# A change to a kernel

A Trainium2 kernel in raw Bass. Each change is traced through the code before it is run; then its result is given, and at the end why.

## The inputs

From the reference program:

~~~python
D_MODEL = 2048
BATCH = 1
SEQ = 1024
DEPTH = 1
DEC_BATCH = 1
DEC_SEQ = 64
PAST_LEN = 256
CHUNK = 64
E_POOL = 1024
N_POOL_GROUPS = 4
POOL_GROUP = E_POOL // N_POOL_GROUPS
POOL_WINDOWS = (2, 4, 8, 16)
POOL_BUF = max(POOL_WINDOWS) - 1
E_CONV = 1024
CONV_WIDTH = 3
CONV_BUF = CONV_WIDTH - 1
SPLIT_SIZES = (E_POOL, E_POOL, E_CONV, E_CONV, E_CONV, E_CONV, D_MODEL, D_MODEL)
IN_COLS = sum(SPLIT_SIZES)
SPLIT_IDX = tuple(int(i) for i in np.cumsum(SPLIT_SIZES)[:-1])
EPS = 1e-6
kernel_name = 'hybrid_pool_shortconv_gated_stream_step'
_drawn_inputs = setup_inputs
def setup_inputs(seed: int = 0) -> dict:
    key = jax.random.key(seed)
    ks = jax.random.split(key, 14)
    f32 = jnp.float32
    return {
        'x_prompt': jax.random.normal(ks[0], (BATCH, SEQ, D_MODEL), f32),
        'x_sample': jax.random.normal(ks[1], (DEC_BATCH, DEC_SEQ, D_MODEL), f32),
        'state_pool': jax.random.normal(ks[2], (DEPTH, DEC_BATCH, POOL_BUF, E_POOL), f32),
        'state_conv': jax.random.normal(ks[3], (DEPTH, DEC_BATCH, CONV_BUF, E_CONV), f32),
        'norm_g': 1.0 + 0.02 * jax.random.normal(ks[4], (DEPTH, D_MODEL), f32),
        'w_in': jax.random.normal(ks[5], (DEPTH, D_MODEL, IN_COLS), f32) * D_MODEL ** -0.5,
        'b_gate': 0.02 * jax.random.normal(ks[6], (DEPTH, 2 * D_MODEL), f32),
        'w_pool_mix': jax.random.normal(ks[7], (DEPTH, N_POOL_GROUPS, POOL_GROUP, POOL_GROUP), f32) * POOL_GROUP ** -0.5,
        'pool_scale': 1.0 + 0.02 * jax.random.normal(ks[8], (DEPTH, E_POOL), f32),
        'w_conv': jax.random.normal(ks[9], (DEPTH, CONV_WIDTH, E_CONV), f32) * CONV_WIDTH ** -0.5,
        'w_proj_pool': jax.random.normal(ks[10], (DEPTH, E_POOL, D_MODEL), f32) * E_POOL ** -0.5,
        'w_proj_conv': jax.random.normal(ks[11], (DEPTH, E_CONV, D_MODEL), f32) * E_CONV ** -0.5,
        'w_out': jax.random.normal(ks[12], (DEPTH, D_MODEL, D_MODEL), f32) * D_MODEL ** -0.5,
        'final_norm_g': 1.0 + 0.02 * jax.random.normal(ks[13], (D_MODEL,), f32),
    }
def setup_inputs(seed=0):
    import zlib
    import numpy as np
    out = dict(_drawn_inputs(seed))
    spreads = {}
    factors = {}
    for name, (base, spread) in spreads.items():
        noise = np.random.default_rng([zlib.crc32(name.encode()), seed]).standard_normal(out[name].shape)
        drawn = base * np.exp(spread * noise) if base else spread * noise
        out[name] = __import__('jax').numpy.asarray(drawn.astype(out[name].dtype))
    for name, factor in factors.items():
        out[name] = (out[name] * factor).astype(out[name].dtype)
    return out
~~~

## The kernel

This version passes the check below. Parts that the changes do not touch are left out, as marked.

~~~python
from contextlib import ExitStack
import concourse.bass as bass
from concourse import mybir
F32 = mybir.dt.float32
F32R = mybir.dt.float32r
ALU = mybir.AluOpType
ACT = mybir.ActivationFunctionType
P = 128
EPS = 1e-6
WINDOWS = (2, 4, 8, 16)
def bass_hybrid_stream_step(nc, x_prompt, x_sample, state_pool, state_conv, norm_g, w_in, b_gate,
                            w_pool_mix, pool_scale, w_conv, w_proj_pool, w_proj_conv, w_out,
# ... lines 13 to 16 left out
    E = w_proj_pool.shape[1]
# ... lines 18 to 20 left out
    GROUP = w_pool_mix.shape[2]
    HALO = POOL_BUF + CONV_BUF
    TOK = SEQ + DEC
    TH = TOK // 2
    HC = TH // 2
    TT = -(-TOK // P)
    KD = D // P
    KE = E // P
    KQ = 4
    NG = E // GROUP
    R = 4
# ... lines 32 to 36 left out
    NQ = 7
    TARGET = ((0, 0), (1, 1), (0, 1), (0, 1), (1, 1), (0, 0), (1, 0))
    XA, ZA, V, BG, CG, ZB, GA = (k * NG for k in range(7))
    GB = GA + 2 * NG
    ORDER, KIND = [], []
# ... lines 42 to 51 left out
    H0, H1, YA, YB, M0, M1 = range(6)
    SIZES = (NIN, NIN, NOUT, NOUT)
    FIRST = [sum(SIZES[:ph]) for ph in range(5)]
    NP = FIRST[4]
    CONV0 = 4 * NG
    GB0 = 8 * NG
# ... lines 58 to 61 left out
    NC = 2
    SLOT0 = NC * NQ - 4 * NC
    CLASSIC = ((0, 0), (1, 0), (2, 1), (3, 1), (0, 2), (1, 2), (2, 3), (3, 3))
    COUPLED = [FIRST[ph + 1] - 2 for ph in (H0, H1, YA, YB)]
    TURN = ((0, 0), (0, 1), (0, 2), (1, 0), (0, 3), (1, 1), (0, 4), (1, 2), (0, 5), (1, 3), (0, 6), (1, 4), (1, 5),
            (1, 6))
    TURN0 = ((0, 1), (0, 0), (1, 0), (0, 2), *TURN[4:])
# ... lines 69 to 71 left out
    QUAD0 = 6
    QUADS = range(QUAD0, COUPLED[H0], 2)
    L0, L1, L2, L3, L4, L5, L6 = range(NQ, 2 * NQ)
# ... lines 75 to 79 left out
    FIRST_LINK_TURN = ((0, 0), (0, L1), (0, 1), (0, L0), (0, 2), (0, 3), (0, L2), (0, 4), (0, L3), (1, 0), (0, L5),
                       (0, L4), (1, 2), (0, L6), (1, 4), (1, 1))
    LAST_LINK_TURN = ((0, 0), (0, L1), (0, 1), (0, L0), (0, 2), (0, Q0), (0, Q1), (0, L2), (0, Q2), (0, Q3), (0, 4),
# ... lines 83 to 101 stand in the diff
    NS = n_slots
    SLOT = {e: s for s, e in AT_SLOT.items()}
    def in_quad(g):
# ... lines 105 to 110 stand in the diff
        return LINKS[0] - 1 <= g <= LINKS[-1]
    def pair_of(s):
        return AT_SLOT[s] if s in AT_SLOT else divmod(s, NQ)
    def done_of(s):
        if s >= NC * NQ:
            return 8 * NC + s - NC * NQ + 1
        g, i = divmod(s - SLOT0, 4)
        return 8 * g + 4 + i + 1
    def split_of_slot(n):
        return n - SLOT0 + 1
    def sums_of(g, q):
        return SUM_COUNT[g, q]
# ... lines 123 to 127 left out
        elif a in LINKS:
# ... lines 129 to 132 left out
    def has_own_sum(n):
        return AT_SLOT[n][1] % NQ in (1, 2, 3, 4) and AT_SLOT[n] not in MOVED_SUMS
    SUM_COUNT, SUM_HOME = {}, {}
    ring_at = 0
# ... lines 137 to 144 stand in the diff
        if a in LINKS:
            SUM_HOME |= {(a, Q1): 0, (a, Q2): 0, (a, Q3): 2, (a, Q4): 2}
    RAW_BEFORE = {m: m - 3 for m in range(3, 2 * NP)}
# ... lines 148 to 152 left out
    RAW_BEFORE[2 * QUAD0 + 3] = 2 * QUAD0 - 1
    for a in QUADS:
        RAW_BEFORE[2 * a + 2] = 2 * a
# ... lines 156 to 161 stand in the diff
    RAW_X, RAW_Y = 3, 4
    RAW_TILE, RAW_COUNT = {}, {}
    for m in range(2 * NP):
# ... lines 165 to 167 left out
    def operands_of(ph, o):
        return NQ * (ph - 1) + o + 1
    ACT_Q = (0, 1, 2, 6)
    act_count, dve_count = {}, {}
# ... lines 172 to 190 left out
    def ring(g):
        ph = phase(g)
        if ph in (H0, H1):
            return (g - (ph == H1)) % 3
        return (g - FIRST[ph] + 1) % 2
# ... lines 196 to 209 left out
    with ExitStack() as ctx:
        def sem(name):
            return ctx.enter_context(nc.semaphore(name))
        def tile(name, shape, dt=F32):
            return ctx.enter_context(nc.sbuf_tensor(name, [P, *shape], dt))
        OPS_B = NQ * KQ * 2 * TH * 4
        PB_B = 2 * TOK * 4
        XE_N = POOL_BUF + SEQ + POOL_BUF + DEC
        U_N = CONV_BUF + SEQ + CONV_BUF + DEC
        XE_B = -(-2 * XE_N * 4 // 32) * 32
# ... lines 220 to 223 left out
        DS0 = WS0 + XE_B
# ... lines 225 to 233 left out
        def at(name, offset, shape, dt=F32):
            n = 4
            for k in shape:
                n *= k
            assert offset + n <= ARENA, name
            return nc.alloc_sbuf_tensor_at(name, [P, *shape], dt, offset=base + offset)
        ops = at("ops", 0, [NQ, KQ, 2, TH], F32R)
        ops_raw = [at(f"ops_raw{q}", q * KQ * 2 * TH * 4, [KQ, 2, TH]) for q in range(NQ)]
        pb = [at(f"pb{k}", PB0 + k * PB_B, [2, TOK]) for k in range(3)]
# ... lines 243 to 257 left out
        waiting = {ph: {o: at(f"waiting{ph}_{o}", WS0, [KQ, TH]) for o in (0, 6)} for ph in (H1, YA, YB)}
        T2_AT = ((DS0, DS0 + DS_B, WS0), (WS0 + DS_B, XE0, XE0 + DS_B))
        t2 = [[at(f"t2_{c}{i}", o, [2, 2, HC], F32R) for i, o in enumerate(T2_AT[c % 2])] for c in (0, 1, 2)]
# ... lines 261 to 266 stand in the diff
        xn = [at(f"xn{t}", place * OP_B + t0 * D * 4, [D])
              for t, (place, t0) in enumerate(((0, 0), (0, 1), (5, 0), (5, 1), (6, 0), (3, 0), (3, 1), (1, 0), (1, 1)))]
        h1raw = at("h1raw", 2 * OP_B, [3, KQ, TOK])
# ... lines 270 to 325 left out
        opq = {ph: nc.dram_tensor(f"opq{ph}", (P, 8, KQ, TH if ph < M0 else AH), F32, kind="Internal").ap()
               for ph in (H1, YA, YB, M0, M1)}
# ... lines 328 to 333 stand in the diff
        flat = [b[:, :, :].rearrange("p b n -> p (b n)") for b in ps]
        def in_couple(g):
            return g in COUPLED or g - 1 in COUPLED
        def bank(s):
            g, q = pair_of(s)
            if in_quad(g):
                x = (first_of(g) - QUAD0) // 2 % 2
                if q >= 2 * NQ:
# ... lines 342 to 347 stand in the diff
                other = third = 2 + g % 2
            if g - 1 in STARTS:
                chain = 3
            k = third if q in (1, 3) else other if q == 5 else chain
            if g < NC:
                k = (s - SLOT0) % 2
            return k
        def link_half(q):
            return 1 if q in (Q1, Q3, Q5) else 0
        def psum(s):
            q = pair_of(s)[1]
            if q >= 2 * NQ:
                return ps[2][:, link_half(q), 0:HC]
            return ps[bank(s)][:, :, 0:HC]
        def out_tile(g):
            return pb_first if g == 0 else pb_second if g == 1 else pb[ring(g)]
        def target(s):
            g, q = pair_of(s)
            c, th = TARGET[q]
            if g < NC:
                g, i = divmod(s - SLOT0, 4)
                th, c = divmod(i, 2)
            return out_tile(g)[:, c, th * TH:(th + 1) * TH].rearrange("p (b n) -> p b n", n=HC)
        def quad_target(s):
            a, q = AT_SLOT[s]
            b, half = TARGET[q - NQ]
            return out_tile(a + b)[:, :, half * HC:(half + 1) * HC]
# ... lines 375 to 379 left out
        def bank_halves(s):
            q = pair_of(s)[1]
            return [(2, link_half(q))] if q >= 2 * NQ else [(bank(s), 0), (bank(s), 1)]
        BANK_BEFORE, last_on = {}, {}
# ... lines 384 to 389 stand in the diff
        def b_block(c, j, k):
            return ops[:, SPLIT_OPS[c], 2 * j:2 * j + 2, :, k * HC:(k + 1) * HC]
        V_B, V_S, V_W = 0, 2 * KD, 2 * KD + KE
# ... lines 393 to 397 left out
        def per_channel(c):
            return vec[:, c:c + 1]
        def f32(a):
            return a.bitcast(F32)
# ... lines 402 to 421 left out
        h1_stored = sem("h1_stored")
        t_made = sem("t_made")
# ... lines 424 to 429 stand in the diff
        t2_kept = sem("t2_kept")
        b01_kept = sem("b01_kept")
        t4_landed = sem("t4_landed")
        b01_landed = sem("b01_landed")
        raw_landed = [sem(f"raw_landed{k}") for k in range(5)]
        s_made = sem("s_made")
        w_hi = sem("w_hi")
        w_lo = sem("w_lo")
        product_done = sem("product_done")
        act_drained = sem("act_drained")
        dve_drained = sem("dve_drained")
        ops_hi = sem("ops_hi")
        ops_lo = sem("ops_lo")
# ... lines 443 to 448 left out
        pb_landed = [sem(f"pb_landed{k}") for k in range(3)]
# ... lines 450 to 459 left out
        mix_done = sem("mix_done")
        za_sigmoid = sem("za_sigmoid")
        za_gated = sem("za_gated")
        ya_made = sem("ya_made")
# ... lines 464 to 471 left out
        gate_made = sem("gate_made")
# ... lines 473 to 576 left out
        block = ctx.enter_context(nc.Block())
# ... lines 578 to 589 left out
        for ph in (H1, YA, YB):
            b = COUPLED[ph - 1] + 1
            for o in range(NQ):
                s = BASE[b - 1] + {0: 1, 6: 7}[o] if o in waiting[ph] else SLOT[b, o] + 1
                LOADED.setdefault(s, []).append((ph, o))
        MERGED_AT = {}
        for g in range(FIRST[YA], NP - 1):
# ... lines 597 to 599 left out
                both = a + 9, a + 11
            elif in_couple(g):
# ... lines 602 to 609 stand in the diff
                STORED_AT[SLOT[a + 2, Q5] + 2] = a + 1
            else:
# ... lines 612 to 614 left out
        QUAD_LOADS = {BASE[QUAD0 - 1] + 4: (2 * QUAD0 + 3,)}
        for a in QUADS:
# ... lines 617 to 620 left out
            elif a + 2 in QUADS:
                at_slots = ((5, 2 * a + 2), (11, 2 * a + 4), (13, 2 * a + 7), (16, 2 * a + 5))
            else:
# ... lines 624 to 629 stand in the diff
        T2_AT_SLOT = {}
        for c in (0, 1):
            for k, o in enumerate(T2_OFF[c]):
# ... lines 633 to 635 left out
        PIECE_STEPS = (L1, L2, L4)
        PIECES = [(a, q) for a in QUADS[1:] for q in PIECE_STEPS]
# ... lines 638 to 663 left out
        USES = 8
# ... lines 665 to 726 left out
        FIRST_SUMS = ((T1, B12, B11), (T2, B22, T1), (T3, B22, B12), (T4, B21, T2))
# ... lines 728 to 739 left out
        landed_after, n_landed = {}, [0, 0, 0]
# ... lines 741 to 746 left out
        def wait_product_drained(eng, s):
            if s in act_count:
                eng.wait_ge(act_drained, act_count[s])
            if s in dve_count:
                eng.wait_ge(dve_drained, dve_count[s])
# ... lines 752 to 767 left out
        def _(sp):
            def load_weights(m):
                if m >= 2 * NP:
                    return
                if RAW_TILE[m] == RAW_X:
# ... lines 773 to 775 left out
                    if ph == H1:
                        sp.wait_ge(yb_made, 2 * NG)
                    if ph in (YA, YB):
                        wait_x_split(sp, ph - 1)
                elif RAW_TILE[m] == RAW_Y:
                    sp.wait_ge(product_done, done_of(SLOT[QUADS[-1], Q1]))
                elif m >= 3:
                    before = RAW_BEFORE[m]
                    g, h = divmod(before, 2)
                    if g < NC:
# ... lines 786 to 791 stand in the diff
                            sp.wait_ge(w_lo, split_of_slot(SLOT[g, L5]))
                        else:
                            sp.wait_ge(w_lo, split_of_slot(SLOT[g - 1, L6]))
                    elif in_quad(g):
                        if g in QUADS:
                            sp.wait_ge(w_lo, split_of_slot(SLOT[g, L5]))
                        else:
                            sp.wait_ge(w_lo, split_of_slot(SLOT[g - 1, L6]))
                            sp.wait_ge(s_made, sums_of(g, 3))
                    else:
                        sp.wait_ge(w_lo, split_of_slot(SLOT[g, 6]))
                sp.dma_start(raw_pair(m), weights_of(m // 2, m % 2)).then_inc(raw_landed[RAW_TILE[m]], 16)
            def load_pieces(a, q):
                n = PIECES.index((a, q))
                if n == 0:
                    sp.wait_ge(product_done, done_of(SLOT[QUAD0, L4]))
                    sp.wait_ge(pieces_stored, 96)
# ... lines 809 to 814 stand in the diff
                kind, i = (KIND[j - 3], (j - 3 - CONV0) // 4) if j >= 3 else (None, 0)
                if j < 3:
                    sp.wait_ge(pb_stored[ring(g)], stored_after[g - 4])
                elif kind == "xa":
                    sp.wait_ge(dve_drained, dve_count[SLOT[before, 6]])
# ... lines 820 to 926 left out
            for s in range(NC * NQ, NS):
# ... lines 928 to 934 left out
                if s == BASE[QUAD0]:
                    sp.wait_ge(product_done, done_of(SLOT[QUAD0 - 1, 6]))
                    sp.wait_ge(b01_kept, 48)
                    sp.wait_ge(t2_kept, 32)
                    for c in (0, 1):
# ... lines 940 to 945 stand in the diff
                    sp.dma_start(f32(b01(2)), kept_t[2]).then_inc(t4_third_landed, 16)
                if s == SLOT[QUADS[-1], Q6] + 1:
                    sp.wait_ge(product_done, done_of(SLOT[QUADS[-1], Q6]))
                    sp.dma_start(f32(b01(2)), kept_b[2]).then_inc(b01_third_landed, 16)
                if s == SLOT[QUADS[-1], L6] + 1:
# ... lines 951 to 957 stand in the diff
                if q == 0:
                    if ph == H1 and j < CONV0 and j % 4 == 1:
# ... lines 960 to 963 left out
                if r is not None and r >= 2:
                    i, c = NOUT - 1, {10: 0, 12: 1}.get(r, -1)
                if ph in (YA, YB) and 0 <= c < 2:
# ... lines 967 to 973 stand in the diff
                for e in LOADED.get(s, ()):
                    load_operand(*e)
# ... lines 976 to 978 left out
                if r == 4:
                    sp.wait_ge(product_done, done_of(SLOT[NP - 1, 0]))
                    load_t(0)
                if r == 6:
                    sp.wait_ge(product_done, done_of(SLOT[NP - 1, 1]))
# ... lines 984 to 1056 left out
        def _(pool):
# ... lines 1058 to 1169 left out
            for s in range(NC * NQ, NS):
# ... lines 1171 to 1181 left out
                    if ph == YA and j == 3:
                        store_states()
                if q == 4 and ph == H1 and CONV0 < j <= GB0 and (j - CONV0) % 4 == 0:
# ... lines 1185 to 1190 stand in the diff
                        pool.dma_start(kept_b[c], f32(b01(c))).then_inc(b01_kept, 16)
                for c in (0, 1):
                    for i in range(3):
                        if (c, 9 + i) in T2_AT_SLOT.get(s, ()):
                            pool.wait_ge(t2_made[c], 10 + i)
                            pool.dma_start(kept_p[i, :, c], f32(t2[c][i][:, :, :, :])).then_inc(pieces_stored, 16)
                for c in (0, 1, 2):
                    if (c, 7) in T2_AT_SLOT.get(s, ()):
                        pool.wait_ge(t2_made[c], 8)
                        pool.dma_start(kept_t[c], f32(t2[c][2][:, :, :, :])).then_inc(t2_kept, 16)
# ... lines 1201 to 1219 left out
        def _(pe):
            def terms(b, w_slot, operand, weights, halves, fresh):
                for w, half in ((hi, 0), (hi, 1), (lo, 0)):
                    if w is lo:
                        pe.wait_ge(w_lo, weights)
                    elif half == 0:
                        pe.wait_ge(w_hi, weights)
                    if w is hi and halves is not None:
                        pe.wait_ge((halves[0], halves[1])[half], halves[2])
                    for kt in range(KQ):
                        for c in (0, 1):
                            mm = nc.tensor.matmul(ps[b][:, c, 0:HC], w[:, w_slot, kt * P:(kt + 1) * P],
                                                  operand[:, kt, half, c * HC:(c + 1) * HC],
                                                  start=fresh and kt == 0 and w is hi and half == 0,
                                                  stop=kt == KQ - 1 and w is lo, skip_group_check=not fresh)
                mm.then_inc(product_done, 1)
# ... lines 1236 to 1265 left out
                      i in (0, 1, 4, 5))
            def quad_product(s):
                a, q = AT_SLOT[s]
# ... lines 1269 to 1275 stand in the diff
                        pe.wait_ge(t2_made[c], T2_STEPS - {L1: 2, L2: 1, L4: 0}[q])
                if (a, q) == (QUAD0, L6):
                    pe.wait_ge(t4_landed, 32)
                b = bank(s)
                for w, half in ((hi, 0), (hi, 1), (lo, 0)):
                    if w is lo:
                        pe.wait_ge(w_lo, split_of_slot(s))
                    elif half == 0:
                        pe.wait_ge(w_hi, split_of_slot(s))
# ... lines 1285 to 1291 stand in the diff
                                                  operand[:, kt, half, :],
                                                  start=i in (0, 1, 5) and kt == 0 and w is hi and half == 0,
                                                  stop=kt == 1 and w is lo, skip_group_check=i not in (0, 1, 5))
                mm.then_inc(product_done, 1)
            def link_product(s):
                a, q = AT_SLOT[s]
                i = q - 2 * NQ
                for before in BANK_BEFORE[s]:
                    wait_product_drained(pe, before)
# ... lines 1301 to 1314 left out
                mm.then_inc(product_done, 1)
            def product(s):
                g, q = AT_SLOT[s]
                ph, j = phase(g), g - FIRST[phase(g)]
                if ph == H0 and g > NC:
                    for before in BANK_BEFORE[s]:
                        wait_product_drained(pe, before)
                    if (g, q) == (QUADS[-1] + 1, 3):
# ... lines 1323 to 1328 stand in the diff
                if g == NC and q in (0, 1, 5):
                    if q == 0:
                        wait_product_drained(pe, NC * NQ - 2)
# ... lines 1332 to 1498 left out
        def _(act):
# ... lines 1500 to 1510 left out
            def quad_drain(s):
# ... lines 1512 to 1526 left out
                elif (g, q) == (a + 1, 0):
                    dst, src = target(s)[:, 0, :], psum(s)[:, 0, :]
# ... lines 1529 to 1534 stand in the diff
                    nc.scalar.copy(t2[c][i][:, :, 0, :], t2_raw[c][i][:, :, 1, :]).then_inc(t2_hi[c], 1)
            def drain(s):
# ... lines 1537 to 1847 left out
            for s in range(NC * NQ, NS):
                g, q = AT_SLOT[s]
                ph, j = phase(g), g - FIRST[phase(g)]
                drain(s - 1)
                split_hi(s + R - 1)
# ... lines 1853 to 1858 stand in the diff
                    input_sigmoid(INPUT_DONE[s], 1)
                if ph == H1:
                    input_post(j, q)
                if ph == YA and j == 2 and q == 4:
                    act.wait_ge(states_turned, 1)
                    nc.scalar.copy(so[0:2 * HALO, :], flat[3][0:2 * HALO, 0:E]).then_inc(states_copied, 1)
# ... lines 1865 to 1887 left out
        def _(dve):
# ... lines 1889 to 1894 left out
            def quad_weight_sum(a, q):
# ... lines 1896 to 1901 left out
                elif q == L3:
                    dve.wait_ge(s_made, sums_of(a, L2))
                    one, other, op = quad_block(a, 0, 1), quad_sum(a, L2), ALU.subtract
                else:
                    one, other, op = quad_block(a, 0, 0), quad_block(a, 1, 0), ALU.subtract
                nc.vector.tensor_tensor(quad_sum(a, q), one, other, op).then_inc(s_made, 1)
            def link_weight_sum(a, q):
                dve.wait_ge(s_made, sums_of(a, {Q1: 3, Q2: Q1, Q3: Q2, Q4: 3}[q]))
                if q == Q1:
                    one, other, op = link_block(a, 0), link_block(a, 1), ALU.add
                elif q == Q2:
                    one, other, op = link_sum(a, Q1), link_block(a - 1, 0), ALU.subtract
                elif q == Q3:
                    one, other, op = link_block(a - 1, 1), link_sum(a, Q2), ALU.subtract
                else:
                    one, other, op = link_block(a - 1, 0), link_block(a, 0), ALU.subtract
                nc.vector.tensor_tensor(link_sum(a, q), one, other, op).then_inc(s_made, 1)
            def weight_sum(n):
# ... lines 1920 to 1923 left out
                for e in LATER_SUMS.get(n, ()):
                    one_weight_sum(*e)
# ... lines 1926 to 1932 stand in the diff
                    read |= {(a, Q3): (a, 2), (a, 4): (a, Q3), (a, Q4): (a, 4)} if a == LINKS[-1] else                         {(a, 4): (a, 2), (a, Q3): (a, 4), (a, Q4): (a, Q3)}
                    if a - 2 in LINKS:
                        read[a, 3] = a - 2, Q6
                else:
                    read = {(a, L2): (a, L1), (a, L3): (a, L2), (a, L4): (a, L3), (a, 3): (a, 1), (a, 4): (a, 2),
                            (b, 1): (a, 3), (b, 2): (a, 4), (b, 4): (a, L4)}
                if (g, q) in read:
                    dve.wait_ge(w_lo, split_of_slot(SLOT[read[g, q]]))
                if (g, q) == (b, 1) and a in LINKS:
                    dve.wait_ge(s_made, sums_of(a, Q3))
# ... lines 1943 to 1949 stand in the diff
                if SUM_COUNT[g, q] == 4:
                    dve.wait_ge(w_lo, split_of_slot(NC * NQ + 1))
# ... lines 1952 to 1962 left out
                elif q == 2:
                    dve.wait_ge(s_made, sums_of(g, 1))
                    a, b, op = sb_of(g, 1), raw_block(g, 0, 0), ALU.subtract
                elif q == 3:
                    dve.wait_ge(s_made, sums_of(g, 2))
                    a, b, op = raw_block(g, 0, 1), sb_of(g, 2), ALU.subtract
# ... lines 1969 to 1974 stand in the diff
                b = a + 1
                after_act = {(a, 2): (a, 1), (a, 3): (a, 2), (a, L0): (a, 0), (a, L2): (a, 0), (a, 4): (a, L2),
# ... lines 1977 to 1997 left out
                each = nc.vector.tensor_tensor(own, own, src, ALU.add)
# ... lines 1999 to 2030 left out
            def t2_step(c, k):
# ... lines 2032 to 2034 left out
                def whole(block):
                    return f32(block[:, :, 0, :]), f32(block[:, :, 1, :])
# ... lines 2037 to 2057 left out
                if k == 2:
                    dst, one, other, op = t1, spare_a, t1, ALU.subtract
                if k == 3:
                    dst, (one, other), op = spare_b, whole(b_block(c, 1, 1)), ALU.add
                if k == 4:
                    dst, one, other, op = t_2, spare_b, t1, ALU.subtract
                if k == 5:
                    dst, (one, other), op = t3, whole(b_block(c, 1, 0)), ALU.add
                if k == 6:
                    dst, one, other, op = t3, t3, t_2, ALU.subtract
                if k == 8:
                    dst, one, other, op = t3, spare_b, spare_a, ALU.subtract
                if k == 7 or k >= 9:
                    i = 2 if k == 7 else k - 9
                    dst, one, other, op = t2[c][i][:, :, 1, :], t2_raw[c][i][:, :, 1, :], f32(t2[c][i][:, :, 0, :]), \
                        ALU.subtract
                nc.vector.tensor_tensor(dst, one, other, op).then_inc(t2_made[c], 1)
# ... lines 2075 to 2080 stand in the diff
                    return
                if in_quad(g):
                    quad_drain(s)
                    return
                c, th = TARGET[q]
                if is_partial(g):
                    if q == 0 and is_kept(g - 1):
                        dve.wait_ge(act_drained, act_count[SLOT[g - 1, 6]])
                        dve.wait_ge(dve_drained, dve_count[SLOT[g - 1, 5]])
# ... lines 2090 to 2096 left out
                if phase(g) == H1 and KIND[g - FIRST[H1]] == "xa" and q >= 3:
                    b = bank(s)
                    src = pb[ring(g)]
                    for k, b0, n in ((0, 0, HC), (1, 0, HC)) if th == 0 else \
# ... lines 2101 to 2103 left out
                        each = nc.vector.tensor_tensor(xe[:, c, e0:e0 + n], ps[b][:, k, b0:b0 + n],
# ... lines 2105 to 2566 left out
            for s in range(NC * NQ, NS):
# ... lines 2568 to 2570 left out
                if s in SPLIT and SPLIT[s][1] == NQ - 1:
                    operand_lo(*SPLIT[s])
                split_lo(s + R - 1)
# ... lines 2574 to 2579 stand in the diff
                    block_sums(SUMS_AT[s], (0, 1))
                if s - 1 in SUMS_AT:
                    block_sums(SUMS_AT[s - 1], (2, 3))
# ... lines 2583 to 2624 left out
~~~

## The check

Each version is built for the chip and then run in the instruction-level simulator with its race detector on. The run must end, and the outputs must be finite and agree with the reference within bounds. A version can fail by a data race, a semaphore race, a deadlock, NaN or inf, wrong values, a read of memory that it has not written, or a refusal by the build. The simulator fills memory that was never written with NaN and refuses most reads of bytes that still belong to an earlier tile.

## Change 1, to the kernel above

~~~diff
--- before.py
+++ after.py
@@ -83,19 +83,22 @@
                       (0, Q4), (0, Q5), (0, L3), (0, Q6), (1, 0), (0, L5), (0, L4), (1, 2), (1, 1), (0, L6), (1, 4),
                       (1, 3))
     LINKS = QUADS[2:]
+    GATE_QUADS = range(FIRST[H1] + GB0 + 2, COUPLED[H1], 2)
+    GATE_TURN = ((0, 0), (0, L0), (0, 1), (0, L1), (0, 2), (0, 3), (0, 4), (0, L2), (0, L3), (1, 0), (0, L5), (1, 1),
+                 (0, L4), (1, 2), (0, L6), (1, 3), (1, 4))
     QUAD_TURNS = {a: QUAD_TURN if a == QUAD0 else FIRST_LINK_TURN if a == QUAD0 + 2 else
                   LAST_LINK_TURN if a == QUADS[-1] else LINK_TURN for a in QUADS}
     assert (COUPLED[H0] - QUAD0) % 2 == 0
     AT_SLOT, BASE = {}, {}
     n_slots = NC * NQ
     for g in range(NC, NP):
-        if g - 1 in COUPLED or g - 1 in QUADS:
+        if g - 1 in COUPLED or g - 1 in QUADS or g - 1 in GATE_QUADS:
             continue
         if g - 1 in STARTS:
             BASE[g] = BASE[g - 1] + NQ
             continue
         BASE[g] = n_slots
-        for b, q in QUAD_TURNS[g] if g in QUADS else TURN0 if g == COUPLED[H0] else TURN if g in COUPLED else \
+        for b, q in GATE_TURN if g in GATE_QUADS else QUAD_TURNS[g] if g in QUADS else TURN0 if g == COUPLED[H0] else TURN if g in COUPLED else \
                 START_TURN if g in STARTS else ((0, q) for q in range(NQ)):
             AT_SLOT[n_slots] = (g + b, q)
             n_slots += 1
@@ -105,6 +108,8 @@
         return QUAD0 <= g < COUPLED[H0]
     def first_of(g):
         return g - (g - QUAD0) % 2
+    def in_gate_quad(g):
+        return GATE_QUADS[0] <= g < COUPLED[H1]
     def in_late_quad(g):
         return in_quad(g) and first_of(g) > QUAD0
     def is_linked(g):
@@ -137,8 +142,11 @@
     for s in range(NC * NQ, NS):
         for e in ([AT_SLOT[s]] if has_own_sum(s) else []) + LATER_SUMS.get(s, []):
             SUM_HOME[e] = ring_at % 3
-            ring_at = 2 if in_late_quad(e[0]) else ring_at + 1
+            ring_at = 2 if in_late_quad(e[0]) else 0 if in_gate_quad(e[0]) else ring_at + 1
             SUM_COUNT[e] = len(SUM_COUNT) + 1
+    for a in GATE_QUADS:
+        SUM_HOME |= {(a, 1): 0, (a, L1): 1, (a, 2): 2, (a, 3): 0, (a, 4): 2, (a, L2): 1, (a, L3): 1, (a, L4): 1,
+                     (a + 1, 1): 0, (a + 1, 2): 2, (a + 1, 3): 0, (a + 1, 4): 2}
     for a in QUADS[1:]:
         SUM_HOME |= {(a, 1): 0, (a, 2): 2, (a, 4): 2, (a + 1, 1): 0, (a + 1, 2): 2, (a + 1, 4): 1, (a + 1, 3): 3,
                      (a, 3): 4 if a in LINKS else 0, (a, L1): 1, (a, L2): 1, (a, L3): 1, (a, L4): 1}
@@ -156,6 +164,12 @@
         RAW_BEFORE[2 * a + 4] = 2 * a + 1
         RAW_BEFORE[2 * a + 5] = 2 * a + (2 if a == QUAD0 else 3)
         RAW_BEFORE[2 * a + (7 if a + 2 in QUADS else 6)] = 2 * a + (3 if a == QUAD0 else 2)
+    RAW_BEFORE[2 * GATE_QUADS[0] + 3] = 2 * GATE_QUADS[0] - 1
+    for a in GATE_QUADS:
+        RAW_BEFORE[2 * a + 2] = 2 * a
+        RAW_BEFORE[2 * a + 4] = 2 * a + 1
+        RAW_BEFORE[2 * a + 5] = 2 * a + 3
+        RAW_BEFORE[2 * a + (7 if a + 2 in GATE_QUADS else 6)] = 2 * a + 2
     COUPLE_H1 = 2 * COUPLED[H0] + 1
     del RAW_BEFORE[COUPLE_H1]
     RAW_BEFORE[COUPLE_H1 + 5] = COUPLE_H1 - 2
@@ -261,6 +275,8 @@
         t2_raw = [[at(f"t2_raw{c}{i}", o, [2, 2, HC]) for i, o in enumerate(T2_AT[c % 2])] for c in (0, 1, 2)]
         ta = at("ta", XE0, [2, 2, 2, HC], F32R)
         s3 = at("s3", WS0 + DS_B, [2, KQ * P])
+        tg = at("tg", DS0, [2, 2, 2, HC], F32R)
+        tg_raw = at("tg_raw", DS0, [2, 2, 2, HC])
         raw_y = at("raw_y", DS0, [2 * KQ * P])
         raw_x = {ph: at(f"raw_x{ph}", XE0, [2 * KQ * P]) for ph in (H0, H1, YA, YB)}
         OP_B = KQ * 2 * TH * 4
@@ -328,6 +344,9 @@
         raw_b = nc.dram_tensor("raw_b", (P, KD, DEC), F32, kind="Internal").ap()
         kept_b = nc.dram_tensor("kept_b", (3, P, 2, 2, HC), F32, kind="Internal").ap()
         kept_t = nc.dram_tensor("kept_t", (3, P, 2, 2, HC), F32, kind="Internal").ap()
+        kept_hb = nc.dram_tensor("kept_hb", (2, P, 2, 2, HC), F32, kind="Internal").ap()
+        kept_ht = nc.dram_tensor("kept_ht", (2, P, 2, 2, HC), F32, kind="Internal").ap()
+        kept_hp = nc.dram_tensor("kept_hp", (3, P, 2, 2, 2, HC), F32, kind="Internal").ap()
         kept_p = nc.dram_tensor("kept_p", (3, P, 2, 2, 2, HC), F32, kind="Internal").ap()
         low = nc.dram_tensor("low", (2, NQ, P, KQ, AH), F32, kind="Internal").ap()
         ps = [ctx.enter_context(nc.psum_tensor(f"ps{b}", [P, 2, 512], F32)) for b in range(4)]
@@ -342,6 +361,9 @@
                     return 2
                 if in_late_quad(g) and g != first_of(g) and not is_linked(g) and q in (1, 3):
                     return 1 - x
+                return {0: x, 2: x, 4: x, 1: 2, 3: 2, L0: 3, L2: 3, L4: 3, L6: 3, L1: 1 - x, L3: 1 - x, L5: 1 - x}[q]
+            if in_gate_quad(g):
+                x = (first_of(g) - GATE_QUADS[0]) // 2 % 2
                 return {0: x, 2: x, 4: x, 1: 2, 3: 2, L0: 3, L2: 3, L4: 3, L6: 3, L1: 1 - x, L3: 1 - x, L5: 1 - x}[q]
             chain, other, third = g % 2, 1 - g % 2, 2
             if in_couple(g):
@@ -384,6 +406,10 @@
         for s in range(NC * NQ, SLOT[COUPLED[H0] + 1, 6] + 1):
             BANK_BEFORE[s] = sorted({last_on[k] for k in bank_halves(s) if k in last_on})
             last_on |= {k: s for k in bank_halves(s)}
+        last_on = {}
+        for s in range(SLOT[GATE_QUADS[0] - 2, 0], SLOT[COUPLED[H1] + 1, 6] + 1):
+            BANK_BEFORE[s] = sorted({last_on[k] for k in bank_halves(s) if k in last_on})
+            last_on |= {k: s for k in bank_halves(s)}
         SPLIT_OPS = (5, 6, 3)
         def b01(c):
             return ops[:, SPLIT_OPS[c], 0:2, :, HC:TH]
@@ -424,6 +450,8 @@
         t2_made = [sem(f"t2_made{c}") for c in range(3)]
         t2_hi = [sem(f"t2_hi{c}") for c in range(3)]
         pieces_stored = sem("pieces_stored")
+        th_made = sem("th_made")
+        th_hi = sem("th_hi")
         ta_landed = sem("ta_landed")
         t4_third_landed = sem("t4_third_landed")
         b01_third_landed = sem("b01_third_landed")
@@ -602,8 +630,12 @@
                 both = a + 13, a + 15
             for c in range(2):
                 MERGED_AT[both[c]] = (g, c)
-        INPUT_DONE = {SLOT[g, 6] + 1: g - FIRST[H1] for g in range(FIRST[H1], FIRST[YA])}
-        STORED_AT = {SLOT[g, 6] + 1: g for g in range(NC, NP - 2) if not in_quad(g)}
+        INPUT_DONE = {SLOT[g, 6] + 1: g - FIRST[H1] for g in range(FIRST[H1], FIRST[YA]) if not in_gate_quad(g)}
+        STORED_AT = {SLOT[g, 6] + 1: g for g in range(NC, NP - 2) if not in_quad(g) and not in_gate_quad(g)}
+        GATES_AT = {}
+        for a in GATE_QUADS:
+            GATES_AT |= {BASE[a] + 12: a, SLOT[a + 1, 4] + 2: a + 1}
+            STORED_AT |= {BASE[a] + 13: a, SLOT[a + 1, 4] + 3: a + 1}
         for a in QUADS:
             STORED_AT[SLOT[a, Q6 if a in LINKS else L5] + 2] = a
             if a + 2 in LINKS:
@@ -624,6 +656,27 @@
                 at_slots = ((7, 2 * a + 2), (9, 2 * a + 5), (16, 2 * a + 4), (17, 2 * a + 6), (20, 2 * a + 7))
             for k, m in at_slots:
                 QUAD_LOADS[BASE[a] + k] = (m,)
+        for a in GATE_QUADS:
+            for k, m in ((3, 2 * a + 2), (9, 2 * a + 4), (12, 2 * a + 5), (13, 2 * a + (7 if a + 2 in GATE_QUADS else 6))):
+                QUAD_LOADS[BASE[a] + k] = (m,)
+        QUAD_LOADS[BASE[GATE_QUADS[0] - 1] + 4] = (2 * GATE_QUADS[0] + 3,)
+        GATE_STEPS = (L1, L2, L4)
+        GATE_PIECES = [(a, q) for a in GATE_QUADS for q in GATE_STEPS]
+        GATE_PIECE_AT = {}
+        for a, q in GATE_PIECES:
+            if q != L1:
+                GATE_PIECE_AT[SLOT[a, L1 if q == L2 else L2] + 1] = (a, q)
+            else:
+                GATE_PIECE_AT[BASE[GATE_QUADS[0] - 1] + 3 if a == GATE_QUADS[0] else SLOT[a - 2, L4] + 2] = (a, q)
+        TH_AT = BASE[FIRST[H1] + CONV0 + 2]
+        TH_STEP_AT, TH_ROUND_AT, TH_STORE_AT = {}, {}, {}
+        for c in (0, 1):
+            for k, o in enumerate((0, 1, 2, 3, 4, 5, 7, 12, 13, 14, 17, 19)):
+                TH_STEP_AT[TH_AT + 26 * c + o] = (c, k)
+            for k, o in enumerate((6, 11, 16, 18)):
+                TH_ROUND_AT[TH_AT + 26 * c + o] = (c, k)
+            for k, o in enumerate((8, 13, 18, 20)):
+                TH_STORE_AT[TH_AT + 26 * c + o] = (c, k)
         T2_STEPS = 12
         t2_at = BASE[NC]
         T2_OFF = ((11, 13, 14, 15, 18, 20, 21, 22, 25, 26, 27, 28), (21, 21, 22, 22, 23, 23, 24, 25, 28, 29, 30, 32))
@@ -786,6 +839,13 @@
                         sp.wait_ge(w_lo, 4 * g + 2 * h + 2)
                     elif h == 0:
                         sp.wait_ge(s_made, sums_of(g, 4))
+                    elif in_gate_quad(g):
+                        if g in GATE_QUADS:
+                            sp.wait_ge(s_made, sums_of(g, L4))
+                            sp.wait_ge(w_lo, split_of_slot(SLOT[g, L5]))
+                        else:
+                            sp.wait_ge(s_made, sums_of(g, 3))
+                            sp.wait_ge(w_lo, split_of_slot(SLOT[g - 1, L6]))
                     elif in_late_quad(g):
                         if g in QUADS:
                             sp.wait_ge(s_made, sums_of(g, L4))
@@ -809,6 +869,13 @@
                 else:
                     sp.wait_ge(product_done, done_of(SLOT[PIECES[n - 1]]))
                 sp.dma_start(f32(ta[:, :, :, :, :]), kept_p[PIECE_STEPS.index(q)]).then_inc(ta_landed, 16)
+            def load_gate_pieces(a, q):
+                n = GATE_PIECES.index((a, q))
+                if n == 0:
+                    sp.wait_ge(pieces_stored, 96 + 128)
+                else:
+                    sp.wait_ge(product_done, done_of(SLOT[GATE_PIECES[n - 1]]))
+                sp.dma_start(f32(tg[:, :, :, :, :]), kept_hp[GATE_STEPS.index(q)]).then_inc(ta_landed, 16)
             def load_partial(g):
                 j = position(g)
                 before = g - 3
@@ -940,6 +1007,17 @@
                         sp.dma_start(f32(b01(c)), kept_t[c]).then_inc(t4_landed, 16)
                 if s in PIECE_AT:
                     load_pieces(*PIECE_AT[s])
+                if s in GATE_PIECE_AT:
+                    load_gate_pieces(*GATE_PIECE_AT[s])
+                if s == BASE[GATE_QUADS[0]] + 2:
+                    sp.wait_ge(product_done, done_of(SLOT[GATE_QUADS[0] - 1, 6]))
+                    sp.wait_ge(b01_kept, 48 + 32)
+                    for c in (0, 1):
+                        sp.dma_start(f32(b01(c)), kept_ht[c]).then_inc(t4_landed, 16)
+                if s == SLOT[GATE_QUADS[-1], L6] + 1:
+                    sp.wait_ge(product_done, done_of(SLOT[GATE_QUADS[-1], L6]))
+                    for c in (0, 1):
+                        sp.dma_start(f32(b01(c)), kept_hb[c]).then_inc(b01_landed, 16)
                 if s == BASE[LINKS[0]] + 3:
                     sp.wait_ge(product_done, done_of(SLOT[QUAD0 + 2, 3]))
                     sp.wait_ge(t2_kept, 48)
@@ -951,7 +1029,7 @@
                     sp.wait_ge(product_done, done_of(SLOT[QUADS[-1], L6]))
                     for c in (0, 1):
                         sp.dma_start(f32(b01(c)), kept_b[c]).then_inc(b01_landed, 16)
-                if q == 0 and r is None and not in_quad(g):
+                if q == 0 and r is None and not in_quad(g) and not in_gate_quad(g):
                     load_weights(2 * g + 3)
                 if r in (3, 8, 9):
                     load_weights(2 * a + {3: 4, 8: 5, 9: 6}[r])
@@ -967,7 +1045,7 @@
                     load_gate((ph - YA) * NOUT + i, c)
                     if ph == YB:
                         load_first_branch(i, c)
-                if q == 4 and r is None and not in_quad(g) and g + 1 != QUAD0:
+                if q == 4 and r is None and not in_quad(g) and not in_gate_quad(g) and g + 1 not in (QUAD0, GATE_QUADS[0]):
                     load_weights(2 * g + 4)
                     if g + 1 in COUPLED:
                         load_weights(2 * g + 5)
@@ -1185,6 +1263,15 @@
                     store_pair(g - 1)
                 if s - 1 in SUMS_AT and ph == H0:
                     store_sums(SUMS_AT[s - 1])
+                if s == TH_AT:
+                    pool.wait_ge(ops_lo, operands_of(H1, 6))
+                    for c in (0, 1):
+                        pool.dma_start(kept_hb[c], f32(b01(c))).then_inc(b01_kept, 16)
+                if s in TH_STORE_AT:
+                    c, k = TH_STORE_AT[s]
+                    pool.wait_ge(th_made, T2_STEPS * c + (7, 8, 11, 12)[k])
+                    dst = (kept_hp[2, :, c], kept_hp[0, :, c], kept_ht[c], kept_hp[1, :, c])[k]
+                    pool.dma_start(dst, f32(tg[:, 0 if k == 3 else 1, :, :, :])).then_inc(pieces_stored, 16)
                 if s == BASE[QUAD0 - 1]:
                     pool.wait_ge(first_lo, NF)
                     for c in (0, 1, 2):
@@ -1269,7 +1356,13 @@
                 i = q - NQ
                 for before in BANK_BEFORE[s]:
                     wait_product_drained(pe, before)
-                if a > QUAD0 and q in PIECE_STEPS:
+                if a in GATE_QUADS and q in GATE_STEPS:
+                    pe.wait_ge(ta_landed, 16 * (len(PIECES) + GATE_PIECES.index((a, q)) + 1))
+                if (a, q) == (GATE_QUADS[0], L0):
+                    pe.wait_ge(ya_made, 4 * NG)
+                if (a, q) == (GATE_QUADS[0], L6):
+                    pe.wait_ge(t4_landed, 32 + 32)
+                if a in QUADS[1:] and q in PIECE_STEPS:
                     pe.wait_ge(ta_landed, 16 * PIECES.index((a, q)) + 16)
                 if a == QUAD0 and q in (L1, L2, L4):
                     for c in (0, 1):
@@ -1285,7 +1378,7 @@
                     for kt in range(2):
                         for c in (0, 1):
                             k = 2 * kt + c
-                            t = t2[c] if a == QUAD0 else [ta[:, c, :, :, :]] * 3
+                            t = t2[c] if a == QUAD0 else [(tg if a in GATE_QUADS else ta)[:, c, :, :, :]] * 3
                             operand = (b_block(c, 0, 0), t[0], t[1], b_block(c, 1, 1), t[2],
                                        b_block(c, 1, 0), b01(c))[i]
                             mm = nc.tensor.matmul(ps[b][:, c, 0:HC], w[:, s % R, k * P:(k + 1) * P],
@@ -1323,6 +1416,13 @@
                         pe.wait_ge(b01_third_landed, 16)
                     if (g, q) == (COUPLED[H0], 5):
                         pe.wait_ge(b01_landed, 32)
+                    terms(bank(s), s % R, ops[:, q], split_of_slot(s), None, q in (0, 1, 5))
+                    return
+                if GATE_QUADS[0] <= g < FIRST[YA]:
+                    for before in BANK_BEFORE[s]:
+                        wait_product_drained(pe, before)
+                    if (g, q) == (COUPLED[H1], 5):
+                        pe.wait_ge(b01_landed, 32 + 32)
                     terms(bank(s), s % R, ops[:, q], split_of_slot(s), None, q in (0, 1, 5))
                     return
                 after_couple = g - 2 in COUPLED
@@ -1529,6 +1629,19 @@
                 else:
                     dst, src = target(s), psum(s)
                 nc.scalar.copy(dst, src).then_inc(act_drained, 1)
+            def th_round(c, k):
+                act.wait_ge(th_made, T2_STEPS * c + (6, 7, 10, 11)[k])
+                if k in (1, 2):
+                    act.wait_ge(pieces_stored, 96 + 64 * c + 16 * k)
+                piece = 0 if k == 3 else 1
+                src = (tg_raw[:, 1, :, 1, :], tg_raw[:, 0, :, 0, :], tg_raw[:, 0, :, 0, :], tg_raw[:, 0, :, 1, :])[k]
+                nc.scalar.copy(tg[:, piece, :, 0, :], src).then_inc(th_hi, 1)
+            def gate_sigmoid(g):
+                for c in range(2):
+                    i = 2 * (ORDER[g - FIRST[H1]] - GA) + c
+                    act.wait_ge(dve_drained, dve_count[SLOT[(g, L5) if g in GATE_QUADS else (g, 4)]])
+                    own = pb[ring(g)][:, c, :]
+                    nc.scalar.activation(own, own, ACT.Sigmoid, bias=per_channel(V_B + i)).then_inc(gate_made, 1)
             def t2_round(c, k):
                 for i in (2,) if k == 7 else (0, 1, 2):
                     act.wait_ge(t2_made[c], 7 if k == 7 else 9)
@@ -1853,6 +1966,10 @@
                 for c, k in T2_AT_SLOT.get(s, ()):
                     if k in (7, 9):
                         t2_round(c, k)
+                if s in TH_ROUND_AT:
+                    th_round(*TH_ROUND_AT[s])
+                if s in GATES_AT:
+                    gate_sigmoid(GATES_AT[s])
                 if ph == H1 and q == 6:
                     input_sigmoid(j, 0)
                 if s in INPUT_DONE:
@@ -1926,7 +2043,12 @@
             def wait_sum_read(g, q):
                 a = first_of(g)
                 b = a + 1
-                if a in LINKS:
+                if a in GATE_QUADS:
+                    read = {(a, 1): (a - 1, 3), (a, 2): (a - 1, 4), (a, L2): (a, L1), (a, L3): (a, L2), (a, L4): (a, L3),
+                            (a, 3): (a, 1), (a, 4): (a, 2), (b, 1): (a, 3), (b, 2): (a, 4), (b, 3): (b, 1),
+                            (b, 4): (b, 2)}
+                    read[a, L1] = (a - 2, L4) if a - 2 in GATE_QUADS else (a - 1, 4)
+                elif a in LINKS:
                     read = {(a, L2): (a, L1), (a, L3): (a, L2), (a, L4): (a, L3), (a, Q1): (a, 1), (a, Q2): (a, Q1),
                             (b, 1): (a, Q2), (b, 2): (a, Q4), (b, 3): (a, Q5), (b, 4): (a, L4),
                             (a, 1): (a - 1, 1), (a, 2): (a - 1, 2), (a, L1): (a - 1, 4)}
@@ -1943,7 +2065,7 @@
                 if (g, q) == (a, 2) and a in LINKS:
                     dve.wait_ge(s_made, sums_of(a - 1, 3))
             def one_weight_sum(g, q):
-                if in_late_quad(g):
+                if in_late_quad(g) or in_gate_quad(g):
                     wait_sum_read(g, q)
                 if SUM_COUNT[g, q] == 1:
                     dve.wait_ge(x_turned, len(TURNS))
@@ -1969,6 +2091,51 @@
                 else:
                     a, b, op = raw_block(g, 0, 0), raw_block(g, 1, 0), ALU.subtract
                 nc.vector.tensor_tensor(sb_of(g, q), a, b, op).then_inc(s_made, 1)
+            def gate_quad_drain(s):
+                g, q = AT_SLOT[s]
+                a = first_of(g)
+                b = a + 1
+                after = {(a, L0): [(a, 0)], (a, L2): [(a, 0), (a, 4)], (a, 3): [(a, 2)], (a, 4): [(a, 1), (a, L0)],
+                         (a, L3): [(a, L2)], (a, L5): [(a, 4), (a, L0)], (b, 0): [(a, L1)], (a, L4): [(b, 0)],
+                         (a, L6): [(b, 0)], (b, 3): [(b, 2)], (b, 4): [(b, 1), (a, L6), (a, L4)]}
+                if s == BASE[a]:
+                    dve.wait_ge(pb_landed[ring(a)], landed_after[a])
+                if q == L1:
+                    dve.wait_ge(pb_landed[ring(b)], landed_after[b])
+                for e in after.get((g, q), ()):
+                    dve.wait_ge(dve_drained, dve_count[SLOT[e]])
+                dve.wait_ge(product_done, done_of(s))
+                own = quad_target(s) if q >= NQ else target(s)
+                each = nc.vector.tensor_tensor(own, own, psum(s), ALU.add)
+                if q == 4:
+                    own = out_tile(g)[:, 1, 0:TH].rearrange("p (b n) -> p b n", n=HC)
+                    each = nc.vector.tensor_tensor(own, own, psum(s), ALU.add)
+                each.then_inc(dve_drained, 1)
+            def th_step(c, k):
+                p0, p1 = tg_raw[:, 0, :, 0, :], tg_raw[:, 0, :, 1, :]
+                q0, q1 = tg_raw[:, 1, :, 0, :], tg_raw[:, 1, :, 1, :]
+                def whole(block):
+                    return f32(block[:, :, 0, :]), f32(block[:, :, 1, :]), ALU.add
+                n = T2_STEPS * c
+                if k == 0:
+                    if c == 0:
+                        dve.wait_ge(mix_done, 4 * NG)
+                    else:
+                        dve.wait_ge(pieces_stored, 96 + 64)
+                if k in (2, 4, 5, 8, 9):
+                    dve.wait_ge(th_made, n + k)
+                if k in (6, 7, 10, 11):
+                    dve.wait_ge(th_hi, 4 * c + (6, 7, 10, 11).index(k) + 1)
+                dst, one, other, op = {
+                    0: lambda: (q0, *whole(b01(c))), 1: lambda: (p0, *whole(b_block(c, 0, 0))),
+                    2: lambda: (p0, q0, p0, ALU.subtract), 3: lambda: (q1, *whole(b_block(c, 1, 1))),
+                    4: lambda: (p1, q1, p0, ALU.subtract), 5: lambda: (q1, q1, q0, ALU.subtract),
+                    6: lambda: (tg[:, 1, :, 1, :], q1, f32(tg[:, 1, :, 0, :]), ALU.subtract),
+                    7: lambda: (tg[:, 1, :, 1, :], p0, f32(tg[:, 1, :, 0, :]), ALU.subtract),
+                    8: lambda: (p0, *whole(b_block(c, 1, 0))), 9: lambda: (p0, p0, p1, ALU.subtract),
+                    10: lambda: (tg[:, 1, :, 1, :], p0, f32(tg[:, 1, :, 0, :]), ALU.subtract),
+                    11: lambda: (tg[:, 0, :, 1, :], p1, f32(tg[:, 0, :, 0, :]), ALU.subtract)}[k]()
+                nc.vector.tensor_tensor(dst, one, other, op).then_inc(th_made, 1)
             def late_quad_drain(s):
                 g, q = AT_SLOT[s]
                 a = first_of(g)
@@ -2075,6 +2242,9 @@
             def drain(s):
                 g, q = pair_of(s)
                 if s not in dve_count:
+                    return
+                if in_gate_quad(g):
+                    gate_quad_drain(s)
                     return
                 if in_late_quad(g):
                     late_quad_drain(s)
@@ -2574,6 +2744,8 @@
                 weight_sum(s + R)
                 for e in T2_AT_SLOT.get(s, ()):
                     t2_step(*e)
+                if s in TH_STEP_AT:
+                    th_step(*TH_STEP_AT[s])
                 if ph == H1:
                     input_post(j, q)
                 if s in SUMS_AT:
~~~

### Trace

1. The diff, hunk by hunk.
- GATE_QUADS and GATE_TURN: slot layout (AT_SLOT, BASE, SLOT) for pairs late in H1.
- in_gate_quad; SUM_HOME for gate sums.
- RAW_BEFORE for gate weight tiles.
- tg and tg_raw at DS0.
- DRAM kept_hb, kept_ht, kept_hp.
- bank() for gate quads; BANK_BEFORE over a second range.
- Semaphores th_made, th_hi.
- INPUT_DONE, STORED_AT, GATES_AT.
- QUAD_LOADS, GATE_PIECE_AT and the TH_* schedules.
- SP: release waits in load_weights, load_gate_pieces, b01 reloads, and two conditions that switch off the ordinary weight loads.
- Pool: stores of kept_hb and of the pieces.
- PE: waits, tg operand, an H1 tail branch.
- ACT: th_round, gate_sigmoid. DVE: sum waits, gate_quad_drain, th_step.

2. Numbers. NG = 4, so GB0 = 32. H1 starts at 40 (E = 1024, forty 256-column groups), so COUPLED[H0] = 38, COUPLED[H1] = 78 and GATE_QUADS = range(74, 78, 2) = 74, 76. The pairs are (74,75) and (76,77), then the couple (78,79). GATE_TURN has 17 entries: offsets 0 (0,0), 1 L0, 2 (0,1), 3 L1, 4 (0,2), 5 (0,3), 6 (0,4), 7 L2, 8 L3, 9 (1,0), 10 L5, 11 (1,1), 12 L4, 13 (1,2), 14 L6, 15 (1,3), 16 (1,4). There is no q 5 or 6, and the INPUT_DONE and STORED_AT comprehensions skip these groups, so no missing SLOT key arises there.

3. Sum homes. Does a new sum overwrite one not yet split? Sum n is issued at s = n-4, after split_lo(n-1). (a,3) at offset 5 waits for the split of (a,1) at 2; (a,4) at 6 for 4; L2 at 7 for 3; L3 at 8 for 7; L4 at 12 for 8; (b,1) at 11 for 5; (b,2) at 13 for 6; (b,3) at 15 for 11; (b,4) at 16 for 13. Every awaited split is at most n-1, so none of these waits is circular. `read[a, L1]` covers home 1 with (a-2, L4) for 76. The homes held by 73 depend partly on left-out lines; with four sums per group from ring_at 2 after the late quads they come out 1, 2, 0, 1, which fits (73,3) for home 0 and (73,4) for home 1.

4. The th chain. For c = 0, th_made runs 1..12. Round 0 waits 6, step 6 waits th_hi 1, and step 6 raises th_made to 7, which store 0 awaits. Round 1 waits 7 and pieces_stored 112. Step 7 gives 8, and store 1 follows. Round 2 waits 10 and 128; step 10 gives 11, store 2. Round 3 waits 11; step 11 gives 12, store 3. For c = 1 step 0 waits 96 + 64 = 160, exactly four stores. Total is 96 + 128, which load_gate_pieces(n = 0) awaits. TH_AT is BASE[58]; the last store is at +46, inside group 64, well before BASE[73] + 3. This sequence is consistent, and each Pool store that reads tg is complete before its bytes are rewritten because the wait is on the DMA's full count.

5. Raw tile releases. 151 follows 147, 150 follows 148, 152 follows 149, 153 follows 151, 155 follows 150, 154 follows 152, 156 follows 153, 157 follows 155, 158 follows 154: one successor each. Load 152 (offset 9) awaits sum (74,L4), issued at s = 8, and the split of L5, s = 7. Load 153 (offset 12) awaits sum (75,3), s = 11, and split L6, s = 11. Load 155 (offset 13) awaits sum (75,4), s = 12. None of these stalls for ever.

6. Which loads are issued? The old rule gives 2g+3 at q = 0 and 2g+4 at q = 4, with, nested under the latter, `if g + 1 in COUPLED:` / `load_weights(2 * g + 5)`. For g = 73, q = 0 issues 149; q = 4 is excluded by `g + 1 not in (QUAD0, GATE_QUADS[0])`. The extra entry at BASE[73] + 4 issues 151. For a = 74 QUAD_LOADS issues 150, 152, 153 and 155 (2a+7, as 76 is a gate quad). For a = 76 it issues 154, 156, 157 and, since 78 is not in GATE_QUADS, 2a+6 = 158.
The old (77,4) issued 158 and 159. The condition now has `not in_gate_quad(g)`, true to exclude g = 77, and the nested call for 2*77+5 = 159 goes with it.

7. Is 159 issued elsewhere? The couple's own loads are `load_weights(2 * a + {3: 4, 8: 5, 9: 6}[r])` with a = 78: 160, 161, 162. After it, g = 80 gives 163 and 164. The last H0 quad, a = 36, shows what is needed: its at_slots end in `(20, 2 * a + 7)`, that is 79 = 2*38+3, the same position relative to the couple as 159 = 2*78+3. The gate list has four entries and lacks the fifth. Left-out SP lines exist, but the passing program already issued 159 by the removed path, so a second issue of it there would have been a duplicate.

8. Consequence. Tile 159 is the second row of weight blocks of group 79. Its sums and splits wait on raw_landed of its tile; the exact line is left out. If its tile is RAW_X, as is likely from load_weights' `ph == H1` case, the needed count for H1 can come only from the YA couple's load at (85,4), far down SP's program. SP reaches that only through waits such as the release of 160 to 162 and product_done, which need group 79's splits and products. If it is an ordinary ring tile, the count can at best be met by a later load, itself released by sums of the couple. DVE and ACT therefore stop at group 79, PE stops with them, and SP waits on their semaphores. A later load satisfying the count early would give wrong values instead, but those releases sit behind the same reads.

9. Remaining places. gate_quad_drain orders each accumulation: (a,L5) waits (a,4) and (a,L0); (b,4) waits (b,1), L6 and L4. gate_sigmoid(74) at offset 12 waits on L5 at 10, the last write to tile a, since L4 and L6 have TARGET first entry 1. PE waits ta_landed at 16*(len(PIECES)+n+1), matching one increment per load. b01 is reloaded by wait 32+32 before (78,5). The scalar copies and tensor_tensor operands are all SBUF except one PSUM operand, legal for VectorE. Whether DS0 is free through H1 rests partly on left-out lines; `mix_done` 4*NG guards some of it.

10. Weighing. The missing load of 159 is on every schedule and is independent of timing. No earlier certain fault appears in the printed lines. The forecast is a hang at the H1 couple, with all engines waiting for weights that no DMA brings.

Verdict before the run: it deadlocks (chance of passing: 9 in 100).

### Result

The version deadlocked.

~~~text
DeadlockException: Deadlock detected!
simulate(): machine quiescent with 13 timeline(s) still parked — deadlock:
  Core 0: SP waits for DVE, DVE waits for SP.
  Core 0: SP is stuck at I-818 (DMACopy, kernel.py:863): s_made (Sem151) is 435 and must be >= 437. DVE I-31054 (TensorTensor, kernel.py:2093) would add 1, but DVE is stuck at it; 68 more instructions would add to it.
  Core 0: DVE is stuck at I-31054 (TensorTensor, kernel.py:2093): raw_landed3 (Sem149) is 16 and must be >= 32. SP I-896 (DMACopy, kernel.py:863) would add 16, but comes 45 instructions after I-818, where SP is stuck; 1 more instruction would add to it.
  Core 0: ACT is stuck at I-25299 (Activation, kernel.py:1610): s_made (Sem151) is 4
~~~

## Trying a fix

Steps 6 to 8 found it: tile 159 is never loaded. DVE I-31054 lacks the missing 16 on `raw_landed3`, the `RAW_X` semaphore; SP I-818 waits for `s_made` 437, and only I-896 and one more load remain. ACT's line is cut. The repair must issue 159 once, ahead of SP's couple releases.

~~~diff
--- before.py
+++ after.py
@@ -661,4 +661,5 @@
                 QUAD_LOADS[BASE[a] + k] = (m,)
         QUAD_LOADS[BASE[GATE_QUADS[0] - 1] + 4] = (2 * GATE_QUADS[0] + 3,)
+        QUAD_LOADS[BASE[GATE_QUADS[-1]] + 14] = (2 * GATE_QUADS[-1] + 7,)
         GATE_STEPS = (L1, L2, L4)
         GATE_PIECES = [(a, q) for a in GATE_QUADS for q in GATE_STEPS]
~~~

The new entry issues 2 * 76 + 7 = 159 one slot after 158, ahead of SP's couple releases, and brings `raw_landed3` to 32. Its wait on `yb_made` passed before the change, and `raw_x` starts at XE0, apart from `tg` at DS0. The other dropped loads, 151 to 158, are all listed. The hang hid the couple's sum homes after group 77 and the later use of DS0, which rest partly on left-out lines, so passing is likely but not certain. Chance of passing: 69 in 100.

The patched version passed the check.

The pass confirms that the missing load of 159 caused the hang, and the patch cures it. It gives up no part of the change. The patched version was not run on a chip. "151 to 158" in the forecast is short by one: the widened guard also drops 150 at group 73, and `QUAD_LOADS` lists it for group 74. The doubts about the couple's sum homes and DS0 rested on left-out lines.

## Why change 1 failed

The deciding rule comes from the code: a load that SP issues and whose count another engine waits for has to stand in SP's program before every SP wait that depends on that engine getting past it. Before the change the nested `load_weights(2 * g + 5)` at group 77 kept this order, ahead of the couple's own loads. A chip running the failing program would hang too, since its semaphores would hold the same unmet waits; not run.

The trace in hindsight. The forecast was right. Steps 6 and 7 decided it, by listing the tiles issued for groups 73 to 77 and finding 159 absent.

Step 10 is false in "all engines waiting for weights that no DMA brings": SP waits for sums from DVE, and a later load would add to the awaited count if SP reached it.

Step 8 left open whether 159 is RAW_X; the message settles that, and its "can come only from the YA couple's load at (85,4)" agrees with the later load named there. The homes of group 73 in step 3 and the free DS0 bytes in step 9 rested on left-out lines. The pass of the patched version supports both for the simulator only.

To carry over. When a guard is widened to replace a regular load schedule with a hand-written list, enumerate every call under the guard, nested ones for the following group included, and match each tile index to one entry of the new list.
